# Reordering the tail of the output projection: a different row tile is finished last, with a new split of its layer norm and earlier loads of late operands

A Trainium2 kernel in Tile, reviewed for correctness before it was run.

## The reference

~~~python
import jax, jax.numpy as jnp
from jax import lax
import numpy as np
D_MODEL = 1024
BATCH = 1
SEQ = 1024
DEPTH = 1
HEAD_DIM = 64
NA_HEADS = 8
NA_WIDTH = NA_HEADS * HEAD_DIM
NA_KH = 8
NA_KW = 16
GRID_W = 64
SWA_Q_HEADS = 8
SWA_KV_HEADS = 2
SWA_WIDTH = SWA_Q_HEADS * HEAD_DIM
SWA_KV_WIDTH = SWA_KV_HEADS * HEAD_DIM
SWA_WINDOW = 128
SWA_BLOCK = 128
ROPE_THETA = 10000.0
MIX_WIDTH = NA_WIDTH + SWA_WIDTH
LN_EPS = 1e-5
MASK_VALUE = -1e30
SECTION_WIDTHS = (NA_WIDTH, NA_WIDTH, NA_WIDTH, NA_WIDTH, SWA_WIDTH, SWA_KV_WIDTH, SWA_KV_WIDTH, SWA_WIDTH)
IN_WIDTH = sum(SECTION_WIDTHS)
SPLIT_POINTS = tuple(sum(SECTION_WIDTHS[:i + 1]) for i in range(len(SECTION_WIDTHS) - 1))
DEEPNORM_ALPHA = (2.0 * DEPTH) ** 0.25
DEEPNORM_BETA = (8.0 * DEPTH) ** -0.25
kernel_name = "hymba_natten_swa_deepnorm_encoder"
def layer_norm(x, gain, bias):
    xf = x.astype(jnp.float32)
    mu = jnp.mean(xf, axis=-1, keepdims=True)
    var = jnp.mean(jnp.square(xf - mu), axis=-1, keepdims=True)
    y = (xf - mu) * lax.rsqrt(var + LN_EPS) * gain.astype(jnp.float32) + bias.astype(jnp.float32)
    return y.astype(x.dtype)
def rotary(t, positions):
    d = t.shape[-1]
    inv_freq = ROPE_THETA ** (-jnp.arange(0, d, 2, dtype=jnp.float32) / d)
    ang = positions.astype(jnp.float32)[:, None] * inv_freq[None, :]
    cos = jnp.cos(ang)[None, :, None, :]
    sin = jnp.sin(ang)[None, :, None, :]
    tf = t.astype(jnp.float32)
    t1, t2 = tf[..., : d // 2], tf[..., d // 2:]
    out = jnp.concatenate([t1 * cos - t2 * sin, t2 * cos + t1 * sin], axis=-1)
    return out.astype(t.dtype)
def neighborhood_attention(q, k, v, rel_bias):
    B, S, H, D = q.shape
    rows = S // GRID_W
    kh = min(NA_KH, rows)
    kw = NA_KW
    qg = q.reshape(B, rows, GRID_W, H, D)
    kg = k.reshape(B, rows, GRID_W, H, D)
    vg = v.reshape(B, rows, GRID_W, H, D)
    cols = jnp.arange(GRID_W)
    col_start = jnp.clip(cols - kw // 2, 0, GRID_W - kw)
    col_idx = col_start[:, None] + jnp.arange(kw)[None, :]
    dc_idx = col_idx - cols[:, None] + (NA_KW - 1)
    scale = D ** -0.5
    def row_block(r):
        r0 = jnp.clip(r - kh // 2, 0, rows - kh)
        q_r = lax.dynamic_index_in_dim(qg, r, axis=1, keepdims=False)
        k_slab = lax.dynamic_slice_in_dim(kg, r0, kh, axis=1)
        v_slab = lax.dynamic_slice_in_dim(vg, r0, kh, axis=1)
        k_win = k_slab[:, :, col_idx]
        v_win = v_slab[:, :, col_idx]
        s = jnp.einsum('bqhd,biqjhd->bhqij', q_r, k_win).astype(jnp.float32) * scale
        dr_idx = r0 + jnp.arange(kh) - r + (NA_KH - 1)
        bias = rel_bias[:, dr_idx[None, :, None], dc_idx[:, None, :]]
        s = s + bias.astype(jnp.float32)[None]
        p = jax.nn.softmax(s.reshape(B, H, GRID_W, kh * kw), axis=-1).reshape(B, H, GRID_W, kh, kw)
        return jnp.einsum('bhqij,biqjhd->bqhd', p.astype(v.dtype), v_win)
    out = lax.map(row_block, jnp.arange(rows))
    return jnp.transpose(out, (1, 0, 2, 3, 4)).reshape(B, S, H * D)
def windowed_gqa_with_sink(q, k, v, sink):
    B, S, HQ, D = q.shape
    HKV = k.shape[2]
    G = HQ // HKV
    wb = SWA_BLOCK
    nb = S // wb
    qb = q.reshape(B, nb, wb, HKV, G, D)
    pad = ((0, 0), (wb, wb), (0, 0), (0, 0))
    kp = jnp.pad(k, pad).reshape(B, nb + 2, wb, HKV, D)
    vp = jnp.pad(v, pad).reshape(B, nb + 2, wb, HKV, D)
    k_band = jnp.concatenate([kp[:, :-2], kp[:, 1:-1], kp[:, 2:]], axis=2)
    v_band = jnp.concatenate([vp[:, :-2], vp[:, 1:-1], vp[:, 2:]], axis=2)
    s = jnp.einsum('bnqkgd,bnjkd->bnkgqj', qb, k_band).astype(jnp.float32) * (D ** -0.5)
    q_off = jnp.arange(wb)[:, None]
    k_off = jnp.arange(3 * wb)[None, :] - wb
    k_abs = jnp.arange(nb)[:, None, None] * wb + k_off[None]
    valid = (jnp.abs(k_off - q_off) <= SWA_WINDOW)[None] & (k_abs >= 0) & (k_abs < S)
    s = jnp.where(valid[None, :, None, None], s, MASK_VALUE)
    sink_col = jnp.broadcast_to(sink.astype(jnp.float32).reshape(1, 1, HKV, G, 1, 1), s.shape[:-1] + (1,))
    p = jax.nn.softmax(jnp.concatenate([s, sink_col], axis=-1), axis=-1)[..., :-1]
    out = jnp.einsum('bnkgqj,bnjkd->bnqkgd', p.astype(v.dtype), v_band)
    return out.reshape(B, S, HQ * D)
def setup_inputs(seed: int = 0) -> dict:
    key = jax.random.key(seed)
    k_x, k_in, k_rpb, k_sink, k_out, k_g, k_b = jax.random.split(key, 7)
    x = jax.random.normal(k_x, (BATCH, SEQ, D_MODEL), jnp.float32)
    col_scale = jnp.concatenate([
        jnp.ones((2 * NA_WIDTH,), jnp.float32),
        jnp.full((NA_WIDTH,), DEEPNORM_BETA, jnp.float32),
        jnp.ones((NA_WIDTH + SWA_WIDTH + SWA_KV_WIDTH,), jnp.float32),
        jnp.full((SWA_KV_WIDTH,), DEEPNORM_BETA, jnp.float32),
        jnp.ones((SWA_WIDTH,), jnp.float32),
    ])
    w_in = jax.random.normal(k_in, (DEPTH, D_MODEL, IN_WIDTH), jnp.float32) * (D_MODEL ** -0.5) * col_scale
    rel_pos_bias = 0.02 * jax.random.normal(k_rpb, (DEPTH, NA_HEADS, 2 * NA_KH - 1, 2 * NA_KW - 1), jnp.float32)
    sink_logits = 0.5 * jax.random.normal(k_sink, (DEPTH, SWA_Q_HEADS), jnp.float32)
    w_out = jax.random.normal(k_out, (DEPTH, MIX_WIDTH, D_MODEL), jnp.float32) * (MIX_WIDTH ** -0.5) * DEEPNORM_BETA
    ln_gain = 1.0 + 0.02 * jax.random.normal(k_g, (DEPTH, D_MODEL), jnp.float32)
    ln_bias = 0.02 * jax.random.normal(k_b, (DEPTH, D_MODEL), jnp.float32)
    return {"x": x, "w_in": w_in, "rel_pos_bias": rel_pos_bias, "sink_logits": sink_logits,
            "w_out": w_out, "ln_gain": ln_gain, "ln_bias": ln_bias}
def reference(x, w_in, rel_pos_bias, sink_logits, w_out, ln_gain, ln_bias):
    B, S, _ = x.shape
    positions = jnp.arange(S, dtype=jnp.int32)
    for layer in range(DEPTH):
        h = jnp.einsum('bsd,de->bse', x, w_in[layer])
        q_a, k_a, v_a, z_a, q_b, k_b, v_b, z_b = jnp.split(h, SPLIT_POINTS, axis=-1)
        y_a = neighborhood_attention(q_a.reshape(B, S, NA_HEADS, HEAD_DIM),
                                     k_a.reshape(B, S, NA_HEADS, HEAD_DIM),
                                     v_a.reshape(B, S, NA_HEADS, HEAD_DIM),
                                     rel_pos_bias[layer])
        qb = rotary(q_b.reshape(B, S, SWA_Q_HEADS, HEAD_DIM), positions)
        kb = rotary(k_b.reshape(B, S, SWA_KV_HEADS, HEAD_DIM), positions)
        y_b = windowed_gqa_with_sink(qb, kb, v_b.reshape(B, S, SWA_KV_HEADS, HEAD_DIM), sink_logits[layer])
        mixed = jnp.concatenate([y_a * jax.nn.silu(z_a), y_b * jax.nn.silu(z_b)], axis=-1)
        y = jnp.einsum('bse,ed->bsd', mixed, w_out[layer])
        x = layer_norm(DEEPNORM_ALPHA * x + y, ln_gain[layer], ln_bias[layer])
    return x
_drawn_inputs = setup_inputs
def setup_inputs(seed=0):
    import zlib
    import numpy as np
    out = dict(_drawn_inputs(seed))
    spreads = {}
    factors = {'rel_pos_bias': 64.0, 'sink_logits': 64.0, 'ln_gain': 7.316, 'ln_bias': 7.415}
    for name, (base, spread) in spreads.items():
        noise = np.random.default_rng([zlib.crc32(name.encode()), seed]).standard_normal(out[name].shape)
        drawn = base * np.exp(spread * noise) if base else spread * noise
        out[name] = __import__('jax').numpy.asarray(drawn.astype(out[name].dtype))
    for name, factor in factors.items():
        out[name] = (out[name] * factor).astype(out[name].dtype)
    return out
~~~

## The kernel before

This version passed the check below.

Parts that the change does not touch are left out, as marked.

~~~python
from contextlib import ExitStack
import concourse.bass as bass
import concourse.tile as tile
from concourse import mybir
from concourse.masks import make_identity
F32 = mybir.dt.float32
F32R = mybir.dt.float32r
F16 = mybir.dt.float16
I32 = mybir.dt.int32
BF16 = mybir.dt.bfloat16
AF = mybir.ActivationFunctionType
ALU = mybir.AluOpType
S = 1024
D = 1024
HD = 64
GW = 64
ROWS = 16
KT = D // 128
ALPHA = 2.0 ** 0.25
EPS = 1e-5
NEG = -1e30
PSCALE = 2.0 ** 14
MSCALE = 2.0 ** -46
QSCALE = 2.0 ** -15
LTT, LPP, BH, ND, NA, NX, F1 = 1, 6, 9, 1, 1, 8, 0.2
NSPLIT, NP = 6, 2
ORDER = ["zb0", "z0", "kb", "zb1", "qb0", "z1", "qb1", "zb2", "qb2", "k0", "qb3", "zb3", "q0", "k1", "q1",
         "k2", "q2", "k3", "q3", "z2", "z3"]
NPRO = 6
NS = 21 - NPRO
NR = 5
FILL = ORDER[NPRO:]
FILL_AT = [0, 8, 17, 25, 33, 41, 49, 57, 66, 74, 82, 90, 98, 106, 113, 121, 123, 125, 126.5, 128, 130, 133, 136]
HEAD_N = [9, 9, 6, 9, 9, 12, 12]
ZTAG = {"z3": "zv", "zb3": "zc", "z2": "zs", "zb1": "zd", "zb2": "ze"}
KO = (2, 3, 4, 5, 6, 7, 0, 1)
X1_AT = ((0,), (1,), (2,), (3, 4), (5,), (6, 7), (), ())
VA_AT = 50
VA_STEP = (0, 1, 1)
ZP = ((4, 5), (6, 7), (0, 1), (2, 3))
NSCAN, SCAN_LD = 4, (2, 3, 5, 7, 9, 11, 13, 16, 19, 22, 25, 28)
SCAN = (2, 3, 1, 0)
M_AT = [45, 50, 56, 87, 95, 104]
M_KEYS = (("A11", 0), ("A12", 0)), (("A22", 0), ("S3", 0)), (("S1", 0), ("S2", 0), ("S4", 0)), \
    (("A11", 1), ("A12", 1)), (("A22", 1), ("S3", 1)), (("S1", 1), ("S2", 1), ("S4", 1))
B_KEYS = [("B22", 2), ("B11", 0), ("B21", 0), ("B11", 1), ("B21", 1), ("B22", 0), ("B22", 1),
          ("B11", 2), ("B21", 2), ("B22", 3), ("B11", 3), ("B21", 3)]
B_LD = [60, 70, 72, 76, 78, 80, 88, 90, 92, 94, 98, 103]
B_AT = [68, 76, 78, 80, 82, 84, 90, 111, 112, 113, 118, 119]
T_KEYS = [("T1", 2), ("T1", 3), ("T2", 2), ("T2", 3), ("T3", 2), ("T3", 3), ("T4", 2), ("T4", 3)]
T_SUM = ((0, 1, 0), (1, 3, 1), (3, 3, 0), (2, 2, 3))
T_SLOT = {"T1": 0, "T3": 1, "T4": 2, "T2": 3}
T_AT, LAST = 122, range(129, 145)
T_GO = 24
POOL_Q, DVE_ADD, DVE_OWN = 2, range(112, 124), 1.1
M2_AT, M3_AT = 113, 122
LATE = 4 * 24 + LPP + 7
WORK = {"act": 0.55, "dve": 0.63, "pool": 1.2}
STEP = (1.88, 1.5, 1.2)
ROOM = {"act": 0.35, "dve": 0.5, "pool": 0.0}
WP = 256
BWIN = (0, 256, 624, 880)
VE = HD + 1
ROPE_PERM = list(range(0, 16)) + list(range(32, 48)) + list(range(16, 32)) + list(range(48, 64))
SWAP = list(range(16, 32)) + list(range(0, 16))
def hybrid_block(ctx, tc, xT, x, wt, wv, wo, bias, sink, gain, lbias, cos, sin, bmask, out):
    nc = tc.nc
    PS = bass.MemoryType.PSUM
    const = ctx.enter_context(tc.tile_pool(name="const", bufs=1))
    big = ctx.enter_context(tc.tile_pool(name="big", bufs=8))
    wp = ctx.enter_context(tc.tile_pool(name="wp", bufs=3))
    zp = ctx.enter_context(tc.tile_pool(name="zp", bufs=1))
    dram = ctx.enter_context(tc.tile_pool(name="dram", bufs=1, space=bass.MemoryType.DRAM))
    ps2 = ctx.enter_context(tc.tile_pool(name="ps2", bufs=2, space=PS))
    ps1 = ctx.enter_context(tc.tile_pool(name="ps1", bufs=1, space=PS))
    def bank(tag):
        bufs = {"pj": 2, "s": 4, "t": 2}[tag]
        return (ps1 if bufs == 1 else ps2).tile([128, 512], F32, tag=tag, name=f"ps_{tag}", bufs=bufs)
    vd = dram.tile([4, GW, ROWS, 4 * VE], F16, name="vd")
    td = dram.tile([2, 128, 4, 1024], F16, name="td")
    tf = dram.tile([2, 128, 4, 512], F32, name="tf")
    taken = [0]
    def big_tile(name, shape=(128, 2, 512), dt=F32R):
# ... lines 84 to 86 left out
        return big.tile(list(shape), dt, tag=tag, name=name)
# ... lines 88 to 93 left out
    def zslot(name, tag="z"):
        return zp.tile([128, S], F32, tag=tag, name=name, bufs=3 if tag == "z" else 1)
    identf = const.tile([128, 128], F32, name="identf")
    make_identity(nc, identf)
    vb = zp.tile([128, 8, 2, 2, HD], F16, tag="zv", name="vb", bufs=1)
    vsc = const.tile([128, 1], F32, name="vsc")
    vrs = const.tile([128, 1], F32, name="vrs")
    zc = const.tile([128, 3], F32, name="zc")
    zi = const.tile([128, 2], F32, name="zi")
    mc = const.tile([128, 1], F32, name="mc")
    wom = const.tile([128, 16], F32, name="wom")
    wog = const.tile([128, 1], F32, name="wog")
    wos = const.tile([128, 1], F32, name="wos")
    wsn = const.tile([128, 1], F32, name="wsn")
    yc = const.tile([128, 1], F32, name="yc")
    invt = const.tile([128, 2], F32, name="invt")
    NT = len(ORDER)
    unit = const.tile([128, 2], F32, name="unit")
    runit = const.tile([128, 2], F32, name="runit")
    xrs, xsc, wvs = unit[:, 0:1], runit[:, 0:1], runit[:, 1:2]
    vdq = const.tile([128, 1], F32, name="vdq")
    NW = NPRO + 1
    wm = const.tile([128, 2 * NPRO + NS], F32, name="wm")
    wg = const.tile([128, NW], F32, name="wg")
    wsc = const.tile([128, NW], F32, name="wsc")
    inv = const.tile([128, NW], F32, name="inv")
    sg = const.tile([128, 3], F32, name="sg")
    rsg = const.tile([128, 1], F32, name="rsg")
    junk = zp.tile([128, 2048], BF16, tag="ze", name="junk", bufs=1)
    warm = const.tile([128, 128], F16, name="warm")
    nc.vector.memset(warm, 0.0)
    ones = const.tile([128, 128], BF16, name="ones")
    nc.vector.memset(ones, 2.0 ** -13)
    bm = const.tile([128, 320], F32, name="bm")
    sk = const.tile([128, 4], F32, name="sk")
    nsk = const.tile([128, 4], F32, name="nsk")
    raws, parts, tiles = {}, {}, {}
    def q_tile(name):
        return tiles["kq"].tile([128, 2 * S], F16, tag="qs", name=name, bufs=2)
    def stk():
        return tiles["kq"].tile([128, S], F16, tag="ks", name="ks", bufs=8)
    ENG = ("act", "dve", "pool", "sp", "any")
# ... lines 136 to 170 left out
    def free_at(eng, room):
        return due[eng] < at_step(clock["step"] + 1) - room
    def pop(eng, n, top=1, same=False):
        q = queues[eng]
        ready = [op for op in q if op.prio <= top and all(
# ... lines 176 to 181 left out
    def fill_in(eng):
# ... lines 183 to 185 left out
        ready = [op for e in (eng, "any") for op in queues[e] if op.prio > 1 and (e == eng or eng in op.cost)
                 and (eng != "dve" or clock["step"] in DVE_ADD or clock["step"] in LAST or op.cost["pool" if "pool" in op.cost else "act"] != SUM["pool"]) and all(
            d.step is not None and d.step + max(d.lag, op.wait) < clock["step"] + (d.eng == eng) and (d.eng == eng or d.fin < now)
            for d in op.deps)]
        if ready:
# ... lines 191 to 199 left out
    NH = 2 * len(ORDER)
    NL = NH - 2 * NR
    def w_load(m):
        if m < NL:
            raw = wp.tile([128, 4, 128], F32, tag="wr", name=f"wr{m}", bufs=5)
            nc.sync.dma_start(raw, wt[m // 2, m % 2])
            raws[m] = raw
    def w_split(m):
        if m >= NH:
            return
        def hi():
            h = wp.tile([128, 4, 128], F16, tag="wh", name=f"wh{m}", bufs=4)
            l = wp.tile([128, 4, 128], F16, tag="wl", name=f"wl{m}", bufs=4)
# ... lines 213 to 227 left out
    def w_scan(m):
        nc.scalar.activation(junk[:, :512], raws[m].rearrange("p k c -> p (k c)"), AF.Abs, accum_out=wm[:, m:m + 1])
    def w_scale(n):
        g, v = wg[:, n:n + 1], inv[:, n:n + 1]
        c, m = (2 * n, 2) if n < NPRO else (2 * NPRO, NS)
# ... lines 233 to 323 left out
    def rope(ps, half):
# ... lines 325 to 327 left out
        raw = tiles["kq"].tile([128, 1024], F32, tag="va", name="rp_raw", bufs=6)[:, :512]
        sw = tiles["kq"].tile([128, 1024], F32, tag="va", name="rp_sw", bufs=6)[:, :512]
# ... lines 330 to 411 left out
    with ExitStack() as vctx:
        vp = vctx.enter_context(tc.tile_pool(name="vp", bufs=2))
        vw = vctx.enter_context(tc.tile_pool(name="vw", bufs=1))
        wvh, wvl = [], []
        wvm = vw.tile([128, KT], F32, name="wvm")
# ... lines 417 to 420 left out
        def wv_stage(k):
            nst[0] += 1
            return vp.tile([128, 640], F32, tag=("wvr", "vt")[(nst[0] - 1) // 3 % 2], name="wvraw", bufs=3)
        def load_x(half, k, cuts=(0, 512)):
            raw = xraw[k] = vp.tile([128, 512], F32, tag="xr", name="xraw", bufs=4)
# ... lines 426 to 434 left out
        def load_wv(k, cuts=(0, 640)):
# ... lines 436 to 439 left out
            h = vw.tile([128, 640], F32R, tag=f"wvh{k}", name=f"wvh{k}")
            l = vw.tile([128, 640], F32R, tag=f"wvl{k}", name=f"wvl{k}")
# ... lines 442 to 449 left out
        def first_tiles():
            xr = vp.tile([128, 512], F32, tag="xr", name="xraw", bufs=4)
            wr = wv_stage(0)
            h = vw.tile([128, 640], F32R, tag="wvh0", name="wvh0")
            l = vw.tile([128, 640], F32R, tag="wvl0", name="wvl0")
# ... lines 455 to 486 left out
        AXX = mybir.AxisListType.X
        xm = const.tile([128, 16], F32, name="xm")
# ... lines 489 to 494 left out
        least = vw.tile([32, 2], F32, name="least")
        nc.gpsimd.memset(least[:, 0:1], 2.0 ** -16)
        nc.gpsimd.memset(least[:, 1:2], 2.0 ** -30)
        def scales():
            g2 = vw.tile([128, 2], F32, name="g2")
            ta, tb = (vw.tile([128, 2, 32], F32, name=f"t{n}") for n in "ab")
            m4 = vw.tile([32, 2, 4], F32, name="m4")
# ... lines 502 to 526 left out
        def x0_again(k):
            xraw[k] = vp.tile([128, 512], F32, tag="xr", name="xraw2", bufs=4)
# ... lines 529 to 542 left out
        def t_load():
            for n in range(4):
                t = vw.tile([128, 640], F32, tag=f"wv{'hl'[n % 2]}{n // 2}", name="wot")
# ... lines 546 to 552 left out
        v32 = [vw.tile([128, 640], F32, name=f"v32_{t}") for t in range(8)]
        vm = vw.tile([128, 8], F32, name="vm")
        def v_out(ps, t, a, eng="act"):
            cs = slice(320 * a, 320 * a + 320)
            if t >= 4:
                nc.scalar.activation(v32[t][:, cs], ps[:, :320], AF.Copy, scale=vdq)
            else:
                (nc.scalar.copy if eng == "act" else nc.vector.tensor_copy)(v32[t][:, cs], ps[:, :320])
        def v_max(t):
            nc.vector.tensor_reduce(vm[:, t:t + 1], v32[t], axis=AXX, op=ALU.max, apply_absolute_value=True)
        tags = ("pj", "pj", "s", "s", "t", "t", "s", "s")
        banks = [bank(t) for t in tags]
        ordered.enter_context(tc.manual_schedule())
        first_tiles()
        interleave(load_x(0, 1), load_wv(1))
        for k in range(KT):
# ... lines 569 to 582 left out
            for a in range(2):
                for ts in ((0, 1), (2, 3)) if k == 0 else ((0, 1, 2, 3),) if k < KT - 1 else ((0,), (1,), (3,), (2,)):
                    for ps in (0,), (1,), (2,):
                        for t in ts:
                            v_mms(banks[2 * t + a], t, a, k, ps)
        x_max(0, 7)
# ... lines 589 to 611 left out
        nc.vector.tensor_mul(vdq, unit[:, 0:1], unit[:, 1:2])
        part = {i: bank(tags[i]) for i in (0, 1, 2, 3, 6, 7)}
        for i, k in enumerate(KO):
            ahead(i + 3)
# ... lines 616 to 623 left out
            if i in (4, 6):
                w_scale(i // 2 - 2)
            if i >= 4:
                v_max(i - 4)
        sums = {}
        def sum_load(i):
            if i < NS:
                sums[i] = big_tile(f"ws{i}", (128, 2, 4, 128), F32)
                nc.sync.dma_start(sums[i], wt[NPRO + i].rearrange("h p k c -> p h k c"))
        for i in range(4):
            sum_load(i)
# ... lines 635 to 638 left out
        for a in range(2):
            ps = bank(tags[4 + a])
            for k in KO:
                v_mms(ps, 6, a, k)
# ... lines 643 to 657 left out
        vg = vw.tile([128, 1], F32, name="vg")
        def v_scale():
            nc.vector.tensor_reduce(vg, vm, axis=AXX, op=ALU.max)
            ps = bank("s")
            nc.tensor.transpose(ps[:, :128], vg.to_broadcast([128, 128]), identf)
            nc.vector.tensor_reduce(vg, ps[:, :128], axis=AXX, op=ALU.max)
            nc.vector.tensor_scalar_max(vg, vg, 2.0 ** -100)
            nc.vector.tensor_scalar(vg.bitcast(I32), vg.bitcast(I32), 0x7F800000, None, op0=ALU.bitwise_and)
            nc.vector.tensor_scalar_mul(vsc, vg, 2.0 ** -14)
            nc.vector.reciprocal(vrs, vsc)
            nc.vector.tensor_scalar_mul(vsc, vsc, 1.0 / PSCALE)
        vts = {}
        def v_part(t):
            if t > 0:
                vt, v3 = vts.pop(t - 1)
                nc.vector.scalar_tensor_tensor(vt[:, :, 1, :HD], v3, vrs, vt[:, :, 0, :HD], op0=ALU.mult, op1=ALU.subtract)
                nc.vector.tensor_copy(vb[:, t - 1], vt[:, 8:10, :, :HD])
                for i in range(2):
# ... lines 676 to 678 left out
            if t < 8:
                vt = vp.tile([128, 10, 2, VE], F16, tag=("vt", "wvr")[t % 2], name=f"vt{t}", bufs=3)
                v3 = v32[t].rearrange("p (h e) -> p h e", e=HD)
                nc.gpsimd.memset(vt[:, 0:8, :, HD:VE], 1.0 / PSCALE)
                nc.scalar.activation(vt[:, :, 0, :HD], v3, AF.Copy, scale=vrs)
                vts[t] = vt, v3
        def sum_w(i):
            t, c = sums[i].rearrange("p h k c -> p (h k c)"), 2 * NPRO + i
            if i >= NS - NR:
                for h in range(2):
                    raws[2 * (NPRO + i) + h] = sums[i][:, h]
            if i not in (1, 4, 7):
                nc.scalar.activation(junk[:, :1024], t, AF.Abs, accum_out=wm[:, c:c + 1])
            else:
                nc.vector.tensor_reduce(wm[:, c:c + 1], t, axis=AXX, op=ALU.add, apply_absolute_value=True)
            sum_load(i + 4)
        def at(c, fn, *a):
            events.setdefault(c, []).append(lambda: fn(*a))
        at(16, v_scale)
        at(20, table_load, "cos", cos, "zc")
        at(20, table_load, "sin", sin, "zs")
        for t in range(9):
            at(30 + 8 * t, v_part, t)
        for i in range(NS):
            at(14 + 14 * i + {11: 6, 13: -2, 14: -16}.get(i, 0), sum_w, i)
        at(217, w_scale, NPRO)
        for c, o in zip((20, 28, 68, 76), T_SUM):
            at(c, t_add, *o)
        at(90, t_store)
        fill.extend(project(n) for n in ORDER[:NPRO])
        run_to(100)
    rawp = ctx.enter_context(tc.tile_pool(name="rawp", bufs=1, reuse_waits="tile"))
    actx = ExitStack()
    tiles["kq"] = ctx.enter_context(tc.tile_pool(name="kq", bufs=4, reuse_waits="tile"))
    ap = actx.enter_context(tc.tile_pool(name="ap", bufs=3, reuse_waits="tile"))
    tiles["ap"] = ap
    def wo_scale():
        ps = bank("t")
        nc.tensor.matmul(ps[:, :16], ones, wom.bitcast(BF16)[:, 1::2], start=True, stop=True)
        nc.vector.tensor_reduce(wog, ps[:, :16], axis=mybir.AxisListType.X, op=ALU.max)
        nc.vector.tensor_scalar_max(wog, wog, 2.0 ** -30)
        nc.vector.tensor_scalar(wog.bitcast(I32), wog.bitcast(I32), 0x7F800000, None, op0=ALU.bitwise_and)
        nc.vector.tensor_scalar(wos.bitcast(I32), wog.bitcast(I32), 0x7F800000, None, op0=ALU.bitwise_xor)
        nc.vector.tensor_scalar_mul(wsn, wos, 0.25)
        nc.vector.tensor_scalar(yc, wog, mc, 4.0, op0=ALU.mult, op1=ALU.mult)
        book("dve", 0.9)
    va = {}
    def big_ap(shape, dt, name):
        return tiles["kq"].tile(shape, dt, tag="va", name=name, bufs=6)
# ... lines 728 to 740 left out
    split = [ap.tile([128, 768], F16, name=f"split{i}", bufs=1) for i in range(NSPLIT)]
    sns = [ap.tile([128, 388], F32, name=f"sn{i}", bufs=1) for i in range(2)]
    for t in split:
        nc.gpsimd.memset(t, 0.0)
    LD = 7
# ... lines 746 to 765 left out
    def stage_load(u, i):
        g, p, j, t = u
        if g == "a" and t == 0:
# ... lines 769 to 772 left out
            ld.step = i
            op = enq("pool", lambda: nc.gpsimd.tensor_scalar(bt, bt, rsg, -1.0, op0=ALU.mult, op1=ALU.mult),
                     ld, prio=0)
            st["bias", p, j] = bt, op
    def stage_qk(u):
        g, p, j, t = u
        n, _m = geom(u)
        ps = bank("s")
        lo = max(t - 1, 0) * 128
        if g == "a":
# ... lines 783 to 797 left out
        book("dve", 0.25 + 0.0011 * n + (0.08 if g == "b" and b in (0, 1, 15) else 0))
        nc.tensor.matmul(ps[:, :n], q, sl[0], start=True, stop=False)
        nc.tensor.matmul(ps[:, :n], q, sl[1], start=False, stop=True)
        s0 = sns[units.index(u) % 2]
        sn, at0 = s0, 0
# ... lines 803 to 810 left out
        nm = ap.tile([128, 1], F32, tag="nm", name="nm", bufs=6)
        c = min(p, 1) if g == "b" else 2
        nc.vector.tensor_tensor_reduce(sn[:, at0:at0 + n], ps[:, :n], bias_t, sg[:, c:c + 1], init,
                                       op0=ALU.add, op1=ALU.min, accum_out=nm)
        st[u, "sn"] = sn
        st[u, "ps"] = ps
        st[u, "nm"] = nm
    def stage_exp(u):
        c = used(u)
        c = slice(c[0], c[1] + (u[0] == "b"))
        book("act", 0.2 + 0.0008 * (c.stop - c.start) + (0.2 if u[0] == "b" else 0))
        sn, nm = st.pop((u, "sn")), st.pop((u, "nm"))
        pt = st.pop((u, "ps"))
        k = units.index(u) % 4
        if k == 0 and u[0] == "b":
            st[units.index(u) // 4, "sm"] = ap.tile([128, 4], F32, tag="sm", name="sm", bufs=4)
        acc = st[units.index(u) // 4, "sm"][:, k:k + 1] if u[0] == "b" else None
        nc.scalar.activation(pt[:, c], sn[:, c], AF.Exp, bias=nm, scale=-1.0, accum_out=acc)
        st[u, "p"] = pt
    def stage_tr(u):
        n, m = geom(u)
        pt = st.pop((u, "p"))
        hl = split[units.index(u) % NSPLIT]
        c = slice(*used(u))
        book("act", 0.06 + 0.00086 * (c.stop - c.start))
        book("dve", 0.07 + 0.00108 * (c.stop - c.start))
# ... lines 837 to 843 left out
        h, l = (hl[:, o + c.start:o + c.stop] for o in (s, 384))
        nc.scalar.activation(h, pt[:, c], AF.Copy, scale=PSCALE)
        nc.vector.scalar_tensor_tensor(l, pt[:, c], PSCALE, h, op0=ALU.mult, op1=ALU.subtract)
        tr = ap.tile([128, 6, 128], F16, tag="tr", name="tr", bufs=BH)
        nc.sync.dma_start(tr[:, :2 * m, :], hl[:, s:s + 256 * m], transpose=True)
        st[u, "tr"] = tr
    def quad(q):
        g, p, j, t = units[4 * q]
        return g, p, j, t // 4
    def stage_pv(q):
        ps = st[q, "o"] = bank("t")
        for m in range(4):
            u = units[4 * q + m]
# ... lines 857 to 861 left out
            for i in range(c):
                k = (max(t - 1, 0) if g == "a" else b_span(u)[1] // 128) + i
                d = slice(0, min(128, n - 128 * i)) if g == "a" else slice(0, 128)
                if g == "a":
                    v = [va[p][d, k, VE * (2 * j + e):VE * (2 * j + e) + (VE, HD)[e]] for e in range(2)]
# ... lines 867 to 872 left out
    def stage_on(q):
        g, p, j, h = quad(q)
        ps = st.pop((q, "o"))
        ri = ap.tile([128, 4], F32, tag="ri", name="ri", bufs=4)
# ... lines 877 to 882 left out
        if j == 0:
            on[g, p, h] = ap.tile([128, 8, HD], F32, tag="on", name="on", bufs=2)
# ... lines 885 to 914 left out
    junk2 = rawp.tile([128, 2, 512], F16, tag="hl", name="junk2", bufs=2)[:, 0].bitcast(BF16)
    wor = rawp.tile([128, 4, 512], F32, tag="raw", name="wor")
# ... lines 917 to 939 left out
    FILL_N = [48] * len(FILL) + HEAD_N
# ... lines 941 to 949 left out
    ZL, ZH = slice(0, 512), slice(512, S)
    on_eng = {"dve": nc.vector, "pool": nc.gpsimd}
    SUM, LOW = {"dve": 1.0, "pool": 1.2}, {"dve": 1.0, "pool": 1.85}
# ... lines 953 to 964 left out
    def t_prep(i):
# ... lines 966 to 969 left out
        def hi(n):
            hl[n] = rawp.tile([128, 2, 512], F16, tag="hl", name=f"wohl{i}{n}", bufs=2)
# ... lines 972 to 990 left out
    def t_late_load(n, *deps):
        key, i = T_KEYS[n]
        def load():
            t_raw[n] = wp.tile([128, 512], F32, tag="wr", name=f"tl{n}", bufs=5)
            nc.sync.dma_start(t_raw[n], tf[i - 2, :, T_SLOT[key]])
        load_ops["tl", n] = enq("sp", load, *deps)
    def t_late(n, low=LOW):
        key = T_KEYS[n]
        def hi():
# ... lines 1000 to 1006 left out
    def x_soon(t):
        def load():
            xr_[t] = big_tile(f"xr{t}", (128, D), F32)
            nc.sync.dma_start(xr_[t], x[t])
        enq("sp", load)
    def b_load(n, *deps):
        key, i = B_KEYS[n]
        b = ("B11", "B12", "B21", "B22").index(key)
        def load():
            b_raw[n] = wp.tile([128, 512], F32, tag="wr", name=f"wob{n}", bufs=5)
            nc.sync.dma_start(b_raw[n], wo[i, :, b])
        load_ops["wo", n] = enq("sp", load, *deps)
    def b_split(n):
        key = B_KEYS[n]
        def hi():
            b_home(n)
            nc.scalar.activation(part[key][0], b_raw[n], AF.Copy, scale=wsn)
        assert len(t_low) == 8
        if key in (("B11", 0), ("B21", 0), ("B11", 1), ("B21", 1)):
# ... lines 1026 to 1040 left out
    def b_home(n):
# ... lines 1042 to 1044 left out
        if key in (("B11", 0), ("B21", 0), ("B11", 1), ("B21", 1)):
            pair_of(rawp.tile([128, 4, 2, 512], F16, tag="raw", name="wo0"), *B_KEYS[n:n + 4])
        elif key in (("B11", 2), ("B11", 3)):
            pair_of(b_tile[n], *B_KEYS[n:n + 2])
        elif key in (("B22", 0), ("B22", 1)):
            pair_of(rawp.tile([128, 1, 2, 512], F16, tag="hl", name=f"wo{n}", bufs=2), key)
# ... lines 1051 to 1054 left out
    def m_split(key, src, *deps, prio=2, home=None, low=SUM):
        def hi():
            if home:
                home()
            nc.scalar.copy(part[key][0], src)
        o = enq("act", hi, *deps, prio=prio, cost=0.65)
        done[key] = [enq("any", lambda eng: on_eng[eng].tensor_sub(part[key][1], src, part[key][0]), o, prio=prio, cost=low)]
# ... lines 1062 to 1089 left out
    def m_home(key, i):
# ... lines 1091 to 1095 left out
        else:
            t = tiles["kq"].tile([128, 2, 512], F16, tag="ks", name=f"{key}_{i}", bufs=8)
# ... lines 1098 to 1109 left out
    LT, LP = LTT, LPP
    LO = LP + 4
    Q30 = LP + 3 + 4 * (len(units) // 4 - 2)
    NU = len(units)
    TERMS = {name: [(a, b, n) for n in range(4)] for name, a, b in (
        ("q1", "A11", "B11"), ("q2", "A12", "B21"), ("q3", "S4", "B22"), ("p4", "A22", "T4"), ("q5", "S1", "T1"),
        ("q6", "S2", "T2"), ("q7", "S3", "T3"))}
    def prod(name, t, ps, es=None, c=(0, 512)):
        o, w = c
        cs = slice(o, o + w)
        terms = TERMS[name]
        fresh = name in ("q1", "q2", "q5") or c != (0, 512)
        for e in range(len(terms)) if es is None else es:
            a, b, i = terms[e]
            need(*done.get((a, i), ()), *done.get((b, i), ()))
            (ah, al), (bh, bl) = part[a, i], part[b, i]
            for n, (lh, rh) in enumerate(((ah, bh), (ah, bl), (al, bh))):
                nc.tensor.matmul(ps[:, cs], lh[:, 128 * t:128 * t + 128], rh[:, cs],
                                 start=(fresh and e == 0 and n == 0), stop=(e == len(terms) - 1 and n == 2), skip_group_check=True)
                yield
    obank = {}
    def out_head(ts, es, tag, name="q1"):
        for t in ts:
            if tag == "pj":
                obank[name, t] = new_group()
                groups.append([])
            elif tag is not None:
                obank[name, t] = bank(tag)
        for e in es:
            for t in ts:
                yield from prod(name, t, obank[name, t], [e])
    def final():
        actx.close()
        fp = ctx.enter_context(tc.tile_pool(name="fp", bufs=2, reuse_waits="tile"))
        eps = fp.tile([128, 1], F32, name="eps", bufs=1)
        nc.vector.memset(eps, EPS)
        nident = fp.tile([128, 128], F32, name="nident", bufs=1)
        nc.vector.tensor_scalar_mul(nident, identf, -1.0)
        xrs, stats = xr_, {}
        def x_load(t):
            xrs[t] = fp.tile([128, D], F32, tag="xr", name="xr", bufs=5)
            nc.sync.dma_start(xrs[t], x[t])
        def x_scale(t):
            nc.scalar.activation(xrs[t], xrs[t], AF.Copy, scale=ALPHA)
        def add(t, a, ps, c=(0, 512), whole=False):
            o, w = c
            xv = xrs[t][:, 512 * a + o:512 * a + o + w]
            nc.vector.scalar_tensor_tensor(xv, ps[:, o:o + w], yc, xv, op0=ALU.mult, op1=ALU.add)
            finish()
            if whole:
                bn(t, a, c)
        def bn(t, a, c):
            o, w = c
            if t not in stats:
                stats[t] = fp.tile([128, 8, 6], F32, name=f"stats{t}", bufs=1)
            b = 128 if t == 7 else 512
            for i in range(w // b):
                n = (512 * a + o) // b + i
                nc.vector.bn_stats(stats[t][:, n, :], xrs[t][:, b * n:b * n + b])
        def row_stats(t):
            mv = fp.tile([128, 2], F32, tag="mv", name="mv")
            nc.vector.bn_aggr(mv, stats[t][:, :8 if t == 7 else 2, :])
            sd = fp.tile([128, 1], F32, tag="sd", name="sd")
            nc.scalar.activation(sd, mv[:, 1:2], AF.Sqrt, bias=eps)
            return mv, sd
        def row_scale(mv, sd):
            rstd = fp.tile([128, 1], F32, tag="rstd", name="rstd")
            nc.vector.reciprocal(rstd, sd)
            nmr = fp.tile([128, 1], F32, tag="nmr", name="nmr")
            nc.vector.tensor_scalar(nmr, mv[:, 0:1], rstd, -1.0, op0=ALU.mult, op1=ALU.mult)
            return rstd, nmr
        HP, H1 = slice(512, 1024), slice(0, 512)
        def norm_ahead(t):
            nc.gpsimd.tensor_mul(xrs[t][:, HP], xrs[t][:, HP], gb[:, HP])
        def norm_last(t):
            ts = slice(128 * t, 128 * t + 128)
            xr, pn = xrs[t], bank("t")
            busy = bank("s")
            for _ in range(40):
                nc.tensor.matmul(busy[:, :128], warm, warm, start=True, stop=True)
            nc.tensor.matmul(pn, identf, xr[:, HP], start=True, stop=False)
            dm, ds = (fp.tile([128, 128], F32, name=n, bufs=1) for n in ("dm", "ds"))
            mv = fp.tile([128, 2], F32, tag="mv", name="mv")
            nc.vector.bn_aggr(mv, stats[t])
            sd = fp.tile([128, 1], F32, tag="sd", name="sd")
            nc.scalar.activation(dm, nident, AF.Copy, scale=mv[:, 0:1])
            nc.scalar.activation(sd, mv[:, 1:2], AF.Sqrt, bias=eps)
            nc.scalar.activation(ds, identf, AF.Copy, scale=sd)
            rstd = fp.tile([128, 1], F32, tag="rstd", name="rstd")
            nc.tensor.matmul(pn, dm, gb[:, HP], start=False, stop=False)
            nc.tensor.matmul(pn, ds, bb[:, HP], start=False, stop=True)
            nc.vector.scalar_tensor_tensor(xr[:, H1], xr[:, H1], mv[:, 0:1], gp, op0=ALU.subtract, op1=ALU.mult)
            nc.vector.reciprocal(rstd, sd)
            nc.vector.scalar_tensor_tensor(xr[:, H1], xr[:, H1], rstd, bp, op0=ALU.mult, op1=ALU.add)
            nc.sync.dma_start(out[ts, H1], xr[:, H1])
            for h, q in ((slice(512, 768), nc.sync), (slice(768, 1024), nc.scalar)):
                nc.scalar.activation(xr[:, h], pn[:, h.start - 512:h.stop - 512], AF.Copy, scale=rstd)
                q.dma_start(out[ts, h], xr[:, h])
        begun = []
        def begin(t):
            begun.append((t, *row_stats(t)))
        def finish():
            while begun:
                norm(*begun.pop())
        def norm(t, *st_):
            ts = slice(128 * t, 128 * t + 128)
            xr, ha, hb = xrs[t], slice(0, 512), slice(512, 1024)
            mv, sd = st_ or row_stats(t)
            rstd, nmr = row_scale(mv, sd)
            both = t in (0, 3, 4)
            h = slice(0, 1024) if both else hb
            nc.scalar.activation(xr[:, h], xr[:, h], AF.Identity, bias=nmr, scale=rstd)
            if not both:
                nc.vector.scalar_tensor_tensor(xr[:, ha], xr[:, ha], mv[:, 0:1], gp, op0=ALU.subtract, op1=ALU.mult)
                nc.vector.scalar_tensor_tensor(xr[:, ha], xr[:, ha], rstd, bp, op0=ALU.mult, op1=ALU.add)
                nc.sync.dma_start(out[ts, ha], xr[:, ha])
            for h in (ha, hb) if both else (hb,):
                if t != 3:
                    norm_half(t, h)
        def norm_half(t, h, between=None):
            xr = xrs[t]
            nc.gpsimd.tensor_mul(xr[:, h], xr[:, h], gb[:, h])
            if between:
                between()
            nc.gpsimd.tensor_add(xr[:, h], xr[:, h], bb[:, h])
            nc.sync.dma_start(out[128 * t:128 * t + 128, h], xr[:, h])
        x_load(5)
        x_load(2)
        x_scale(0)
        a, b = ([obank.get((name, t)) for t in range(4)] for name in ("q2", "q1"))
        m_last(lambda: add(0, 0, b[0]))
        x_load(6)
        gb, bb = big_tile("gb", (128, D), F32), zslot("bb")
        nc.sync.dma_start(gb, gain.partition_broadcast(128))
        nc.sync.dma_start(bb, lbias.partition_broadcast(128))
        for t in (3, 7):
            x_load(t)
# ... lines 1247 to 1249 left out
        for n in (6, 7):
            t_late(n, {"pool": LOW["pool"]})
        def run(name, t, ps, *args):
            list(prod(name, t, ps, *args))
            return ps
        def q5(t):
            cb.append(run("q5", t, bank("t")))
            add(4 + t, 1, cb[t])
        def q6(t):
            run("q6", t, b[t])
            add(t, 1, b[t])
        def q7(t):
            run("q7", t, b[t])
            add(4 + t, 1, b[t], whole=True)
        def q3(t):
            run("q3", t, cb[t])
            add(t, 1, cb[t], whole=True)
            begin(t)
            if t > 1:
                finish()
        def p4(t):
            run("p4", t, b[t])
            add(4 + t, 0, b[t], whole=True)
            begin(4 + t)
            if t > 1:
                finish()
        def q2(t, *es):
            a[t] = a[t] or bank("pj" if t == 3 else "s")
            run("q2", t, a[t], *es)
        def c11(t):
            add(t, 0, a[t], whole=True)
        cb = [run("q5", t, bank("t"), range(3)) for t in range(2)]
        q2(0, (3,))
        q2(1, (3,))
        q6(0)
        for t in range(2):
            run("q5", t, cb[t], (3,))
            add(4 + t, 1, cb[t])
        add(1, 0, b[1])
        c11(0)
        q7(0)
        c11(1)
        x_scale(2)
        q3(0)
        x_scale(6)
        add(2, 0, b[2])
        q6(1)
        p4(0)
        gp, bp = bank("pj"), bank("s")
        nc.scalar.copy(gp, gb[:, H1])
        nc.scalar.copy(bp, bb[:, H1])
        q5(2)
        q7(1)
        x_scale(3)
        q3(1)
        add(3, 0, b[3])
        q6(2)
        p4(1)
        x_scale(7)
        q2(2)
        q7(2)
        c11(2)
        q5(3)
        q3(2)
        q6(3)
        p4(2)
        q2(3)
        c11(3)
        q3(3)
        run("q7", 3, b[3])
        add(7, 1, b[3])
        add(7, 0, b[3])
        bn(7, 1, (0, 512))
        norm_half(3, slice(0, 512), lambda: norm_ahead(7))
        norm_half(3, slice(512, 1024))
        for c, tag in ((0, 256), "t"), ((256, 128), "s"), ((384, 128), "t"):
            add(7, 0, run("p4", 3, bank(tag), None, c), c, whole=True)
        norm_last(7)
    def m_last(between):
        z, za = zt[ZP[3][1]], zt[ZP[3][0]]
        need(*done["S3", 3])
        for key in ("A12", "A22", "S1", "S2", "S4"):
            m_home(key, 3)
        def hi(key, src):
            nc.scalar.copy(part[key, 3][0], src)
        def lo(eng, key, src):
            eng.tensor_sub(part[key, 3][1], src, part[key, 3][0])
# ... lines 1337 to 1342 left out
        nc.vector.tensor_sub(z[:, ZL], z[:, ZL], za[:, ZL])
        between()
        lo(nc.vector, "S2", za[:, ZL])
        lo(nc.gpsimd, "A22", z[:, ZH])
# ... lines 1347 to 1349 left out
        lo(nc.gpsimd, "S1", za[:, ZH])
    fill.extend((out_head((0,), range(3), "pj"), out_head((1,), range(3), "pj"), out_head((0, 1), (3,), None),
                 out_head((0,), range(3), "s", "q2"), out_head((1,), range(3), "s", "q2"),
                 out_head((2,), range(4), "s"), out_head((3,), range(4), "s")))
    def late_loads():
        t_soon(0)
        x_soon(0)
        t_soon(3)
        t_late_load(5, t_fin[0])
        t_late(5)
        x_soon(4)
        x_soon(1)
        t_late_load(6, t_fin[1])
        t_soon(1)
        t_soon(2)
        t_late_load(7, t_fin[2])
    sp_at = []
    clock["step"] = 0
    due.update({e: 0.0 for e in ENG})
    for i in range(-LD, NU + LO):
        if 0 <= i + LD < NU:
            stage_load(units[i + LD], i)
# ... lines 1372 to 1380 left out
        if i in SCAN_LD:
            n, b = divmod(NSCAN + SCAN_LD.index(i), 4)
            wo_load(SCAN[n], b, *scans[-4:-3])
            wo_scan(SCAN[n], b)
        if i >= T_GO and i % 8 == 6 and len(scans) == 16 and all(op.step is not None and op.fin + 3 < at_step(i) for op in scans):
            wo_scale()
            scans.clear()
# ... lines 1388 to 1394 left out
        if i in B_AT:
            n = B_AT.index(i)
            b_split(n)
            if n >= 7:
                t_late_load(n - 7, b_ops[n])
        if i in M_AT:
            m_queue(M_AT.index(i))
# ... lines 1402 to 1404 left out
        if i == M3_AT:
            m_kq(3, ("A11",))
            m_sums([("S3", 3)])
        if i == T_AT:
            for n in range(5):
                t_late(n)
        if i == 129:
            late_loads()
        if bulk["last"] == i:
            sp_at.append(i)
        if i >= 118:
            pop("sp", 3)
        elif sum(j > i - 3 for j in sp_at) < 2:
# ... lines 1418 to 1449 left out
        if m == 1 and 0 <= q < NU // 4:
            stage_on(q)
        pop("dve", ND, same=True)
        if i < NU:
            stage_exp(units[i])
# ... lines 1455 to 1467 left out
def _host(inputs):
# ... lines 1469 to 1510 left out
    sg = np.tile(np.repeat([-1.0, 1.0], 16), 2)
    arr["cos"] = np.tile(c[f], (2, 1)).astype(np.float32)
    arr["sin"] = np.tile(s[f] * sg[:, None], (2, 1)).astype(np.float32)
# ... lines 1514 to 1516 left out
_NAMES = ["xT", "x", "wt", "wv", "wo", "bias", "sink", "gain", "lbias", "cos", "sin", "bmask"]
def kernel(**inputs):
    import concourse.bacc as bacc
    from concourse.bass_utils import run_bass_kernel_spmd
    host = _host(inputs)
    nc = bacc.Bacc("TRN2", target_bir_lowering=False, num_devices=1)
    arrays, args = {}, []
    for name in _NAMES:
        a = host[name]
        arrays[f"in_{name}"] = a
        args.append(nc.dram_tensor(f"in_{name}", a.shape, mybir.dt.from_np(a.dtype), kind="ExternalInput").ap())
    o = nc.dram_tensor("out_0", (1024, 1024), F32, kind="ExternalOutput").ap()
    with tile.TileContext(nc, schedule_with_timeline_sim=True) as tc, ExitStack() as ctx:
        hybrid_block(ctx, tc, *args, o)
    r = run_bass_kernel_spmd(nc, [arrays], core_ids=[0])
    return r.results[0]["out_0"].reshape(1, 1024, 1024)
~~~

## The change

The change makes row tile 3, rather than row tile 7, the last to be finished. Its final product is then the column-split `q3`, and the `q7` and `p4` products of tile 7 run as ordinary accumulations and take the ordinary norm path. In the last layer norm, columns 0 to 383 go through the PE, while the remaining columns go through VectorE using gain and bias copies held in PSUM, with a new bank `gq` for columns 384 to 511. Loads and splits of the late `T` operands start earlier, and one weight scale is computed slightly later, to shorten waits.

~~~diff
--- before.py
+++ after.py
@@ -700,9 +700,9 @@
         for t in range(9):
             at(30 + 8 * t, v_part, t)
         for i in range(NS):
             at(14 + 14 * i + {11: 6, 13: -2, 14: -16}.get(i, 0), sum_w, i)
-        at(217, w_scale, NPRO)
+        at(224, w_scale, NPRO)
         for c, o in zip((20, 28, 68, 76), T_SUM):
             at(c, t_add, *o)
         at(90, t_store)
         fill.extend(project(n) for n in ORDER[:NPRO])
@@ -1161,15 +1161,15 @@
         def bn(t, a, c):
             o, w = c
             if t not in stats:
                 stats[t] = fp.tile([128, 8, 6], F32, name=f"stats{t}", bufs=1)
-            b = 128 if t == 7 else 512
+            b = 128 if t == 3 else 512
             for i in range(w // b):
                 n = (512 * a + o) // b + i
                 nc.vector.bn_stats(stats[t][:, n, :], xrs[t][:, b * n:b * n + b])
         def row_stats(t):
             mv = fp.tile([128, 2], F32, tag="mv", name="mv")
-            nc.vector.bn_aggr(mv, stats[t][:, :8 if t == 7 else 2, :])
+            nc.vector.bn_aggr(mv, stats[t][:, :8 if t == 3 else 2, :])
             sd = fp.tile([128, 1], F32, tag="sd", name="sd")
             nc.scalar.activation(sd, mv[:, 1:2], AF.Sqrt, bias=eps)
             return mv, sd
         def row_scale(mv, sd):
@@ -1177,61 +1177,62 @@
             nc.vector.reciprocal(rstd, sd)
             nmr = fp.tile([128, 1], F32, tag="nmr", name="nmr")
             nc.vector.tensor_scalar(nmr, mv[:, 0:1], rstd, -1.0, op0=ALU.mult, op1=ALU.mult)
             return rstd, nmr
-        HP, H1 = slice(512, 1024), slice(0, 512)
+        HP, HQ, H1 = slice(0, 384), slice(384, 512), slice(512, 1024)
         def norm_ahead(t):
             nc.gpsimd.tensor_mul(xrs[t][:, HP], xrs[t][:, HP], gb[:, HP])
         def norm_last(t):
             ts = slice(128 * t, 128 * t + 128)
             xr, pn = xrs[t], bank("t")
-            busy = bank("s")
             for _ in range(40):
-                nc.tensor.matmul(busy[:, :128], warm, warm, start=True, stop=True)
-            nc.tensor.matmul(pn, identf, xr[:, HP], start=True, stop=False)
+                nc.tensor.matmul(gq[:, :128], warm, warm, start=True, stop=True)
+            nc.tensor.matmul(pn[:, HP], identf, xr[:, HP], start=True, stop=False)
             dm, ds = (fp.tile([128, 128], F32, name=n, bufs=1) for n in ("dm", "ds"))
             mv = fp.tile([128, 2], F32, tag="mv", name="mv")
             nc.vector.bn_aggr(mv, stats[t])
             sd = fp.tile([128, 1], F32, tag="sd", name="sd")
             nc.scalar.activation(dm, nident, AF.Copy, scale=mv[:, 0:1])
             nc.scalar.activation(sd, mv[:, 1:2], AF.Sqrt, bias=eps)
             nc.scalar.activation(ds, identf, AF.Copy, scale=sd)
             rstd = fp.tile([128, 1], F32, tag="rstd", name="rstd")
-            nc.tensor.matmul(pn, dm, gb[:, HP], start=False, stop=False)
-            nc.tensor.matmul(pn, ds, bb[:, HP], start=False, stop=True)
-            nc.vector.scalar_tensor_tensor(xr[:, H1], xr[:, H1], mv[:, 0:1], gp, op0=ALU.subtract, op1=ALU.mult)
-            nc.vector.reciprocal(rstd, sd)
-            nc.vector.scalar_tensor_tensor(xr[:, H1], xr[:, H1], rstd, bp, op0=ALU.mult, op1=ALU.add)
-            nc.sync.dma_start(out[ts, H1], xr[:, H1])
-            for h, q in ((slice(512, 768), nc.sync), (slice(768, 1024), nc.scalar)):
-                nc.scalar.activation(xr[:, h], pn[:, h.start - 512:h.stop - 512], AF.Copy, scale=rstd)
-                q.dma_start(out[ts, h], xr[:, h])
+            nc.tensor.matmul(pn[:, HP], dm, gb[:, HP], start=False, stop=False)
+            nc.tensor.matmul(pn[:, HP], ds, bb[:, HP], start=False, stop=True)
+            halves = (H1, gp, bp), (HQ, gq[:, 128:256], gq[:, 256:384])
+            for h, g, _ in halves:
+                nc.vector.scalar_tensor_tensor(xr[:, h], xr[:, h], mv[:, 0:1], g, op0=ALU.subtract, op1=ALU.mult)
+                if h is H1:
+                    nc.vector.reciprocal(rstd, sd)
+            for h, _, o in halves:
+                nc.vector.scalar_tensor_tensor(xr[:, h], xr[:, h], rstd, o, op0=ALU.mult, op1=ALU.add)
+                if h is H1:
+                    nc.sync.dma_start(out[ts, h], xr[:, h])
+            nc.scalar.activation(xr[:, HP], pn[:, HP], AF.Copy, scale=rstd)
+            nc.sync.dma_start(out[ts, HQ], xr[:, HQ])
+            nc.scalar.dma_start(out[ts, HP], xr[:, HP])
         begun = []
         def begin(t):
             begun.append((t, *row_stats(t)))
         def finish():
             while begun:
                 norm(*begun.pop())
         def norm(t, *st_):
             ts = slice(128 * t, 128 * t + 128)
-            xr, ha, hb = xrs[t], slice(0, 512), slice(512, 1024)
+            xr, ha, hb = xrs[t], slice(512, 1024), slice(0, 512)
             mv, sd = st_ or row_stats(t)
             rstd, nmr = row_scale(mv, sd)
-            both = t in (0, 3, 4)
+            both = t in (0, 4, 7)
             h = slice(0, 1024) if both else hb
             nc.scalar.activation(xr[:, h], xr[:, h], AF.Identity, bias=nmr, scale=rstd)
             if not both:
                 nc.vector.scalar_tensor_tensor(xr[:, ha], xr[:, ha], mv[:, 0:1], gp, op0=ALU.subtract, op1=ALU.mult)
                 nc.vector.scalar_tensor_tensor(xr[:, ha], xr[:, ha], rstd, bp, op0=ALU.mult, op1=ALU.add)
                 nc.sync.dma_start(out[ts, ha], xr[:, ha])
             for h in (ha, hb) if both else (hb,):
-                if t != 3:
-                    norm_half(t, h)
-        def norm_half(t, h, between=None):
+                norm_half(t, h)
+        def norm_half(t, h):
             xr = xrs[t]
             nc.gpsimd.tensor_mul(xr[:, h], xr[:, h], gb[:, h])
-            if between:
-                between()
             nc.gpsimd.tensor_add(xr[:, h], xr[:, h], bb[:, h])
             nc.sync.dma_start(out[128 * t:128 * t + 128, h], xr[:, h])
         x_load(5)
         x_load(2)
@@ -1294,11 +1295,13 @@
         x_scale(6)
         add(2, 0, b[2])
         q6(1)
         p4(0)
-        gp, bp = bank("pj"), bank("s")
+        gp, bp, gq = bank("pj"), bank("s"), bank("s")
         nc.scalar.copy(gp, gb[:, H1])
         nc.scalar.copy(bp, bb[:, H1])
+        nc.scalar.copy(gq[:, 128:256], gb[:, HQ])
+        nc.scalar.copy(gq[:, 256:384], bb[:, HQ])
         q5(2)
         q7(1)
         x_scale(3)
         q3(1)
@@ -1309,23 +1312,20 @@
         q2(2)
         q7(2)
         c11(2)
         q5(3)
+        add(3, 1, cb[3])
+        q6(3)
         q3(2)
-        q6(3)
+        q7(3)
         p4(2)
+        p4(3)
         q2(3)
         c11(3)
-        q3(3)
-        run("q7", 3, b[3])
-        add(7, 1, b[3])
-        add(7, 0, b[3])
-        bn(7, 1, (0, 512))
-        norm_half(3, slice(0, 512), lambda: norm_ahead(7))
-        norm_half(3, slice(512, 1024))
+        norm_ahead(3)
         for c, tag in ((0, 256), "t"), ((256, 128), "s"), ((384, 128), "t"):
-            add(7, 0, run("p4", 3, bank(tag), None, c), c, whole=True)
-        norm_last(7)
+            add(3, 1, run("q3", 3, bank(tag), None, c), c, whole=True)
+        norm_last(3)
     def m_last(between):
         z, za = zt[ZP[3][1]], zt[ZP[3][0]]
         need(*done["S3", 3])
         for key in ("A12", "A22", "S1", "S2", "S4"):
@@ -1354,16 +1354,14 @@
     def late_loads():
         t_soon(0)
         x_soon(0)
         t_soon(3)
-        t_late_load(5, t_fin[0])
-        t_late(5)
         x_soon(4)
         x_soon(1)
-        t_late_load(6, t_fin[1])
         t_soon(1)
+        for n in (6, 7):
+            t_late_load(n, t_fin[n - 5])
         t_soon(2)
-        t_late_load(7, t_fin[2])
     sp_at = []
     clock["step"] = 0
     due.update({e: 0.0 for e in ENG})
     for i in range(-LD, NU + LO):
@@ -1407,8 +1405,10 @@
             m_sums([("S3", 3)])
         if i == T_AT:
             for n in range(5):
                 t_late(n)
+            t_late_load(5, t_fin[0])
+            t_late(5)
         if i == 129:
             late_loads()
         if bulk["last"] == i:
             sp_at.append(i)
~~~

## The check

The check is the build for the chip, then a run in the instruction-level simulator with its race detector on. The run must end, and the outputs must be finite and agree with the reference within bounds. The ways it can end:

A. it passes
B. a data race: two accesses to the same memory (SBUF, PSUM or DRAM) that nothing orders, a PSUM bank conflict among them
C. a semaphore race: a wait that different increments can meet, or an increment or clear that is not ordered with a wait and can change what the wait sees
D. deadlock or hang: instructions wait on each other for ever, whether the build finds the cycle, the simulator stops, or the run times out
E. NaN or inf turns up in an output or on the way
F. wrong values: finite, but they differ from the reference by more than the check allows
G. a read of memory that was never written or still holds another tile's data, or an access out of bounds
H. the build refuses the kernel: no space, an operand or instruction that the hardware rules do not allow, or a check of the builder such as low-precision accumulation
I. the chip stops the program with an error

## The review, before the run

**Algebra of the new order.** For row tile 3, the second half now receives `add(3, 1, cb[3])` (q5), then q1+q6 from `q6(3)`, then three fresh `q3` pieces. This equals the old q5+q3 accumulation plus q1+q6. `prod` sets `fresh` for any `c != (0, 512)`, so the pieces start cleanly. For tile 7, `q7(3)` and `p4(3)` extend `b[3]` in the order used for other tiles. Safe.

**Statistics.** With `b = 128 if t == 3`, `c11(3)` fills groups 0–3 and the pieces fill 4,5 / 6 / 7. `bn_aggr(mv, stats[t])` reads eight written groups. Tile 7 fills groups 1 and 0 and reads two. Safe.

**Norm columns.** `HP` 0–383, `HQ` 384–511 and `H1` 512–1023 cover each column once. `gp` and `bp` now hold gain and bias for 512–1023, and `norm` swaps `ha` and `hb` to match. Tiles 0, 4 and 7 use `both`, so norms 0 and 4 do not need `gp` early. `norm_ahead(3)` follows the statistics of the first half. Safe.

**Warm-up matmuls in `gq[:, :128]`.** They use `start=True` in the bank that holds the copies at 128–383. The Trainium skill's page "PSUM — Partial Sum Buffer" says this clears written-bits, not data, and that VectorE can still read the data. Each vector instruction takes one PSUM tensor. Dependency tracking serialises same-bank accesses of two different engines within one tile, as here in `gq`. Safe.

**Late loads.** `t_late_load(5, t_fin[0])` follows `t_late(0..4)` at step 122, and loads 6 and 7 keep `t_fin[1]` and `t_fin[2]`. The order of the five `wr` slots stays 5, 6, 7. Moving `w_scale` to 224 is safe if the first split of group 6 is emitted later. That code is not shown, so a small risk remains.

**PSUM slots, the least trusted place.** `bank` gives pj 2, s 4 and t 2, which is all eight banks. The `out_head` fills leave:
- pj: `b[0]`, `b[1]`
- s: `a[0]`, `a[1]`, `b[2]`, `b[3]`
- t: then takes `cb[0]`, `cb[1]`

`c11(0)` and `c11(1)` free two s slots, and `p4(0)` frees one pj slot. Then `gp, bp, gq = bank("pj"), bank("s"), bank("s")` takes one pj and both free s slots. The s slots are now `b[2]`, `b[3]`, `bp`, `gq`: 4 of 4.

Next comes `q2(2)`. Its allocation is unchanged: `a[t] = a[t] or bank("pj" if t == 3 else "s")`. `a[2]` is `None`, so this asks for a fifth s tile. The candidates to be released are:
- `bp` and `gq` are read in `norm_last(3)`, at the very end.
- `b[2]` is read last by the `add` in `p4(2)`, after `q2(2)`, `q7(2)`, `c11(2)`, `q5(3)`, `q6(3)`, `q3(2)` and `q7(3)`.
- `b[3]` is read last in `p4(3)`, later still.

No slot is released before the first matmul of `q2(2)`. PE instructions behind it, `q7(2)` through `p4(2)`, are the ones that would release `b[2]`. Previously only `bp` was taken, which left exactly one s slot for `a[2]`.

Reordering could escape by running `p4(2)` ahead of `q2(2)`. However, the kernel enters `tc.manual_schedule()` through a separate stack called `ordered`. The step loop and the deferred `finish()` calls also rely on written order. If that mode still holds in `final`, the slot wait is a cycle that the build finds. The pj slot freed by `p4(1)` is idle at that moment, but `a[2]` does not ask for it.

The main uncertainty is whether manual order still covers `final`, since the end of `ordered` is not shown.

Chances: A 13%, B 1%, C 1%, D 79%, E 1%, F 2%, G 1%, H 2%, I 0%.
Forecast: D

## The result

The version deadlocked.

~~~text
DeadlockException: Deadlock detected!
Tile ps_s_5971 (needed by I-5972, InstMatmult from kernel.py::1127) is waiting for a slot of tag 's' of pool 'ps2' (bufs=4); all of that tag's slots are held by ps_s_5548, ps_s_5653, ps_s_5862, ps_s_5863.
If the tiles on a line above must be live at the same time, raise bufs= for their tag or give some of them another tag.
  line 1529, in kernel: with tile.TileContext(nc, schedule_with_timeline_sim=True) as tc, ExitStack() as ctx:
~~~

## The repair

A later version passed the same check. Against the failing version:

~~~diff
--- before.py
+++ after.py
@@ -1290,34 +1290,35 @@
         c11(0)
         q7(0)
         c11(1)
         x_scale(2)
         q3(0)
         x_scale(6)
         add(2, 0, b[2])
         q6(1)
         p4(0)
-        gp, bp, gq = bank("pj"), bank("s"), bank("s")
+        gp, bp = bank("pj"), bank("s")
         nc.scalar.copy(gp, gb[:, H1])
         nc.scalar.copy(bp, bb[:, H1])
-        nc.scalar.copy(gq[:, 128:256], gb[:, HQ])
-        nc.scalar.copy(gq[:, 256:384], bb[:, HQ])
         q5(2)
         q7(1)
         x_scale(3)
         q3(1)
         add(3, 0, b[3])
         q6(2)
         p4(1)
         x_scale(7)
         q2(2)
         q7(2)
         c11(2)
+        gq = bank("s")
+        nc.scalar.copy(gq[:, 128:256], gb[:, HQ])
+        nc.scalar.copy(gq[:, 256:384], bb[:, HQ])
         q5(3)
         add(3, 1, cb[3])
         q6(3)
         q3(2)
         q7(3)
         p4(2)
         p4(3)
         q2(3)
         c11(3)
~~~

## Which parts matter

Each of these was run through the same check:

- only the part of the repair at lines 1315 to 1315 (from `q5(3)`) of the failing version: passed the check

## Why

The fault is one allocation of long life in a tag that has no slot to spare: `gp, bp, gq = bank("pj"), bank("s"), bank("s")`. The `bank` function gives tag `s` four slots.

**Counting the `s` slots in code order.**

1. The `fill` entries `out_head((0,), range(3), "s", "q2")`, the same for row 1, `out_head((2,), range(4), "s")` and `out_head((3,), range(4), "s")` take four slots. They become `a[0]`, `a[1]`, `b[2]` and `b[3]`.
2. `c11(0)` and `c11(1)` hold the last reads of `a[0]` and `a[1]`. Two slots come free.
3. The changed line takes both, for `bp` and `gq`. The four `nc.scalar.copy` calls write into the three new tiles.
4. `q2(2)` finds `a[2]` empty and runs `a[t] = a[t] or bank("pj" if t == 3 else "s")`. This is a fifth `s` tile, first written by the matmul in `prod`.

**Where the holders end.** All four are last used after `q2(2)` in code order:
- `b[2]`: the `add` in `p4(2)`
- `b[3]`: the `add` in `p4(3)`
- `bp` and `gq`: `norm_last(3)`

So the first matmul of `q2(2)` waits for a slot, and every release lies behind it. The matmuls that lead to those releases follow it on the same engine.

The message agrees. `ps_s_5971` is needed by an `InstMatmult` at the matmul of `prod`. The holders `ps_s_5862` and `ps_s_5863` have consecutive numbers, as two `s` tiles made on one line would. The other two, `ps_s_5548` and `ps_s_5653`, are older and fit `b[2]` and `b[3]`. The message does not give the variable names of the holders, so this match rests on the count and the order.

In the earlier version `bp` was the only `s` tile taken at that place, and `b[2]`, `b[3]`, `bp` and `a[2]` made exactly four. Its `busy` bank was taken only inside `norm_last`.

**The repair.** It creates `gq` after `c11(2)`. That call holds the last read of `a[2]`, so `gq` takes a slot after `a[2]` has finished with one. No moment then needs more than four live `s` tiles. By the time the middle piece of `q3` asks for an `s` bank, `p4(2)` and `p4(3)` have released two more.

The run of parts decides what matters. The insertion before `q5(3)` passed alone, with the old three-way assignment and its early copies still in place. By the code, the name `gq` is then bound again before `norm_last` reads it. The first `gq` tile therefore ends at its two copies and can give its slot to `a[2]`. Deleting the early allocation and copies is tidying: it saves a tile and two copies that nothing reads.

This is a cure and not a silenced check, because the long-lived `gq` no longer holds a slot at the moment when `q2(2)` needs one. Nothing else in the change needed repair. The later `w_scale`, the earlier late loads, the new column split and the new statistics groups stay as they were in the version that passed. Raising `bufs` for `s` was not run. The tags' slots already add up to 2 + 4 + 2 = 8, the number of banks.

The evidence does not show where the `manual_schedule` context closes. The exception shows only that no reordering freed a slot.

## On a chip

The build raised `DeadlockException`, so no program came out that could harm a chip. The limit is how `bank` divides the banks by tag: by the code, a `pj` slot has been released by `p4(1)` when `q2(2)` asks for an `s` slot.

## The review in hindsight

The review was right on the letter and on the place. The step that decided it was counting live tiles at each allocation and then at the next request: "The s slots are now `b[2]`, `b[3]`, `bp`, `gq`: 4 of 4", followed by the unchanged line of `q2` as the fifth request. It also placed the last use of each holder after `q2(2)`, which separates a deadlock from a short wait.

It left open whether reordering could let `p4(2)` run first; the exception settled that it did not. One wording is loose. It says the PE instructions behind `q2(2)` would release `b[2]`, but the last access, as its own list of holders states, is the VectorE read in the `add` of `p4(2)`, which waits for those matmuls. The conclusion is the same.

## What to carry to other kernels

When a change adds a tile that lives to the end of a phase, recount the live tiles of its tag at every later allocation, including lines that the change does not touch. For each holder, find its last access in code order; if all of them lie behind the waiting instruction, the build can stop with a deadlock. Creating the long-lived tile after the last short-lived user of the tag can remove the fault without more slots.
